# A change to a kernel

A Trainium2 kernel in Tile. Each change is traced through the code before it is run; then its result is given, and at the end why.

## The inputs

From the reference program:

~~~python
D_MODEL = 1024
BATCH = 1
SEQ = 1024
DEPTH = 2
HEAD_DIM = 64
SWA_HEADS = 8
SWA_KV_HEADS = 2
SWA_WINDOW = 128
SWA_BLOCK = SWA_WINDOW
RWKV_HEADS = 8
RWKV_DIM = RWKV_HEADS * HEAD_DIM
RWKV_W_LORA = 64
RWKV_A_LORA = 64
RWKV_G_LORA = 128
RWKV_GN_EPS = 64e-5
NSA_HEADS = 16
NSA_KV_HEADS = 4
CMP_LEN = 32
CMP_STRIDE = 16
CMP_HIDDEN = 256
SEL_LEN = 64
N_SEL = 8
NSA_WINDOW = 256
NSA_QBLOCK = 64
N_BRANCH = 3
D_FF = 2816
CONV_WIDTH = 3
NORM_EPS = 1e-6
N_EVEN = (DEPTH + 1) // 2
N_ODD = DEPTH // 2
SWA_Q_COLS = SWA_HEADS * HEAD_DIM
SWA_KV_COLS = SWA_KV_HEADS * HEAD_DIM
SWA_COLS = SWA_Q_COLS + 2 * SWA_KV_COLS
RWKV_SPLITS = (RWKV_DIM, RWKV_DIM, RWKV_DIM, RWKV_W_LORA, RWKV_A_LORA, RWKV_G_LORA)
RWKV_COLS = sum(RWKV_SPLITS)
HY_COLS = SWA_COLS + RWKV_COLS
HY_OUT = SWA_Q_COLS + RWKV_DIM
NSA_KV_COLS = NSA_KV_HEADS * HEAD_DIM
NSA_SPLITS = (NSA_HEADS * HEAD_DIM,) + (NSA_KV_COLS,) * 6 + (NSA_HEADS * N_BRANCH,)
NSA_COLS = sum(NSA_SPLITS)
~~~

The reference program's inputs, by name, type and shape:

~~~text
x: float32 [1, 1024, 1024]
mix_pre_g: float32 [2, 1024]
mix_post_g: float32 [2, 1024]
ffn_pre_g: float32 [2, 1024]
ffn_post_g: float32 [2, 1024]
hy_w_in: float32 [1, 1024, 2560]
hy_w_out: float32 [1, 1024, 1024]
swa_sinks: float32 [1, 8]
rwkv_mu: float32 [1, 1792]
rwkv_w0: float32 [1, 512]
rwkv_w2: float32 [1, 64, 512]
rwkv_a0: float32 [1, 512]
rwkv_a2: float32 [1, 64, 512]
rwkv_g2: float32 [1, 128, 512]
rwkv_k_k: float32 [1, 512]
rwkv_k_a: float32 [1, 512]
rwkv_r_k: float32 [1, 8, 64]
rwkv_ln_g: float32 [1, 512]
rwkv_ln_b: float32 [1, 512]
nsa_w_in: float32 [1, 1024, 2608]
nsa_w_out: float32 [1, 1024, 1024]
nsa_cmp_pos_k: float32 [1, 32, 64]
nsa_cmp_w1_k: float32 [1, 32, 64, 256]
nsa_cmp_w2_k: float32 [1, 256, 64]
nsa_cmp_pos_v: float32 [1, 32, 64]
nsa_cmp_w1_v: float32 [1, 32, 64, 256]
nsa_cmp_w2_v: float32 [1, 256, 64]
ffn_w_up: float32 [2, 1024, 5632]
ffn_conv_w: float32 [2, 3, 2816]
ffn_conv_b: float32 [2, 2816]
ffn_w_down: float32 [2, 2816, 1024]
~~~

## The kernel

This version passes the check below. Parts that the changes do not touch are left out, as marked.

~~~python
import math
from contextlib import ExitStack, contextmanager
from itertools import chain, product
import numpy as np
import concourse.bass as bass
import concourse.tile as tile
from concourse import mybir
F32 = mybir.dt.float32
F32R = mybir.dt.float32r
BF16 = mybir.dt.bfloat16
AF = mybir.ActivationFunctionType
ALU = mybir.AluOpType
AX = mybir.AxisListType
PSUM = bass.MemoryType.PSUM
DRAM = bass.MemoryType.DRAM
T = 1024
DM = 1024
DFF = 2816
NF = DFF // 128
CH = 64
NCH = T // CH
UT = 256
UC = UT // CH
NU = T // UT
NEG = -1e30
EPS = 1e-6
GELU_C = math.sqrt(2.0 / math.pi)
GELU_A = 0.044715
DECAY = math.exp(-0.5)
HYBRID_ORDER = """K0 - K0 K0 - K1 - K1 - K1 K2 - - - - K2 - I0 I0 K2 - R0 - R0 K3 I0 - I0 K3 R1 - K3 R1 - I1 R2 - I1 -
- I1 I0 - R2 - I1 R3 - R3 - - - I1""".split()
SHIFT_ORDER = "M--MM----MMMM--M-"
MIX_ORDER = "SSSSSSSMSMMMMSMMMMSSSSSMSSM", "MMMMPMMMPPMMMPMMMMMMPPPP"
NSA_FIRST = 14, 15, 18, 19, 12, 16
CMP_ORDER = "CCC---CCCCC-CCC-C-CCCC"
NSA_ORDER = "0 - 0 0 - 1 0 - - 1 - 1 - 2 1 - A - A 2 A - 2 A - 3 2 - 3 - A 3 A A 3".split()
X_PLAN = "vpvpvpvv"
PRE_PLAN = "pvpvpvpv"
ACC_PLAN = {e: ("0 " + f"0{e} " * 6 + "1").split() for e in "pv"}
SQ_PLAN = "0 1 1p 0p 1p 0p 1v 2".split()
END_PLAN = "0 0v 0v 0p 1 1v 1v 2".split()
OP_SQ = ("sq", 4, 512),
FFN_SQ = ("u", 3, 512), ("g", 2, 514), ("q", 2, 512), ("u", 3, 512), ("g", 2, 514), ("q", 2, 512), ("u", 3, 512)
OUT_LAG = 1
AHEAD = 2
P_AFTER = 0, 1, 5, 8, 8, 11, 14, 15
OP_FIRST = 4, 8
OP_PLACES = ((95, 7, 43, 23), (9, 7, 48, 7, 2)), ((60, 7, 48, 7), (9, 7, 48, 7, 2))
END_PLACES = (9, 11), None, (10, 8), None
FFN_PLACES = (9, 7, 48, 8), (9, 7, 48, 7, 3)
COLS = {}
def _columns():
    o = 0
    for name, n in (("mix_pre", 16), ("mix_post", 16), ("ffn_pre", 16), ("ffn_post", 16), ("mu", 14), ("w0", 4),
                    ("a0", 4), ("k_k", 4), ("k_a", 4), ("r_k", 4), ("ln_g", 4), ("ln_b", 4), ("conv_w", 132),
                    ("conv_b", 44)):
        COLS[name] = o
        o += n
    return o
NCOL = _columns()
def f(ap):
    return ap.bitcast(F32)
class Halves:
    def __init__(self, pool, later=None):
        self.pool, self.later, self.half, self.n = pool, later, [None] * 2, 0
    def room(self, half, dt=F32R):
        self.n += 1
        name = f"h{half}{self.n}"
        if half == 0 or not self.later:
            tiles = [self.pool.tile([128, 8, 512], dt, tag=f"{part}{half}", bufs=1, name=part + name)
# ... lines 71 to 73 left out
        for g in range(4):
            if g == 2:
                both = self.later.tile([128, 2, 2, 512], dt, tag="Q1", bufs=1, name=f"q{name}")
                tiles = both[:, 0], both[:, 1]
            else:
                tiles = [self.later.tile([128, 2, 512], dt, tag=tag, bufs=bufs, name=f"{part}{g}{name}")
                         for part, tag, bufs in (("hi", "K1w", 1), ("lo", "K1s", 1))] if g == 3 else \
                    [self.later.tile([128, 2, 512], dt, tag="st", bufs=4, name=f"{part}{g}{name}") for part in ("hi", "lo")]
# ... lines 82 to 84 left out
    def new(self, half):
        self.half[half] = self.room(half)
        return self.half[half]
class Trunk:
    def __init__(self, ctx, tc, A, out):
        self.ctx, self.tc, self.nc, self.A, self.out = ctx, tc, tc.nc, A, out
        nc = tc.nc
        self.const = ctx.enter_context(tc.tile_pool(name="const", bufs=1))
        self.dram = ctx.enter_context(tc.tile_pool(name="dr", bufs=1, space=DRAM))
        self.cols = self.const.tile([128, NCOL], F32, name="cols")
        nc.sync.dma_start(self.cols, A["cols"])
        self.ident = self.const.tile([128, 128], F32, name="ident")
        nc.sync.dma_start(self.ident, A["ident"])
        self.ones = self.const.tile([128, 2], F32, name="ones")
        nc.vector.memset(self.ones, 1.0)
        self.mhalf = self.const.tile([128, 16], F32, name="mhalf")
        nc.vector.memset(self.mhalf, -0.5)
        self.x_d = [self.dram.tile([DM, T], F32, name=f"x_d{i}") for i in range(3)]
        self.o_d = [self.dram.tile([DM, T], F32, name=f"o_d{i}") for i in range(2)]
        self.n = 0
        self.ready = []
    def col(self, name, i=0):
        o = COLS[name] + i
        return self.cols[:, o:o + 1]
    def pool(self, name, side="left"):
        return self.tc.tile_pool(name=name, bufs=1, side=side, reuse_waits="tile")
    @contextmanager
    def psum(self, name, **banks):
        assert sum(banks.values()) <= 8
        with self.tc.tile_pool(name=name, bufs=1, space=PSUM, reuse_waits="tile") as self.ps:
            self.banks = banks
            yield
    @contextmanager
    def weights(self, name, bufs=4, raw=1, side="left"):
        self.wbufs, self.rbufs, self.wx = bufs, raw, None
        with self.pool(name, side) as self.wp:
            yield
    @contextmanager
    def more_weights(self, name, side):
        with self.pool(name, side) as self.wx:
            yield
        self.wx = None
    def pt(self, tag, shape=None):
        self.n += 1
        return self.ps.tile(shape or [128, 512], F32, tag=tag, name=f"p{tag}{self.n}", bufs=self.banks[tag])
    def prefetch(self, srcs):
        units = [self.wunit(src) for src in srcs]
        self.ready += units
    def wunit(self, src, n=1024, in_order=False):
# ... lines 134 to 137 left out
        raw = wp.tile([128, n], F32, tag="wraw", bufs=self.rbufs, name=f"wraw{self.n}")
        if self.wx and self.nw % (bufs + 2) >= bufs:
            wp, bufs = self.wx, 2
        hi = wp.tile([128, n], F32R, tag="whi", bufs=bufs, name=f"whi{self.n}")
        lo = wp.tile([128, n], F32R, tag="wlo", bufs=bufs, name=f"wlo{self.n}")
# ... lines 143 to 153 left out
    def split(self, hi, lo, x, lo_eng=None):
        copy = self.nc.scalar.copy(hi, x)
        (lo_eng or self.nc.vector).tensor_sub(lo, x, f(hi))
        return copy
    def mm3(self, ps, wh, wl, hh, hl, start, stop):
        for w, h, first, last in (wh, hh, start, False), (wh, hl, False, False), (wl, hh, False, stop):
            self.mm = self.nc.tensor.matmul(ps, w, h, start=first, stop=last)
            if self.fences:
                self.fence()
    def order(self, later, earlier):
        self.tc.add_manual_dep(later.ins, earlier.ins.name, mybir.DependencyInfo(
            mybir.DependencyClass.NoSync, mybir.DependencyReason.DATA), reason="order")
    def drain(self, ins):
        if self.held:
            self.held[0] -= 1
            if self.held[0] == 0:
                self.order(self.held[1], ins)
                self.held = None
    def fence(self):
        if self.passed is not None:
            self.order(self.mm, self.passed)
        self.fences[0][0] -= 1
        if self.fences[0][0] == 0:
            _, group = self.fences.pop(0)
            for ins in group:
                self.order(ins, self.mm)
            self.passed = group[-1]
    def proj_half(self, w, h, half, m=128):
        (wh, wl), (hh, hl) = w, h.half[half]
        ps = self.pt("pj")
        for k in range(8):
            self.mm3(ps[:m], wh[:, k * m:k * m + m], wl[:, k * m:k * m + m], hh[k], hl[k], k == 0, k == 7)
        return ps
    def sumsq(self, x, c, pool, plan):
# ... lines 188 to 193 left out
        sq = (self.sqp or pool).tile([128, width], F32, tag=tag, bufs=bufs, name=f"sq{self.n}")[:, 0:x.shape[1]]
# ... lines 195 to 201 left out
    def row_rsqrt(self, ss, pool, places=None):
# ... lines 203 to 205 left out
        sums = [nc.tensor.matmul(p1[:, j:j + 1], x[:, j * 128:j * 128 + 128], self.ones[:, 0:1], start=i == 0,
                                 stop=i == len(ss) - 1) for j in range(n) for i, x in enumerate(ss)]
        v = pool.tile([128, 4], F32, tag="rv", bufs=2, name=f"rv{self.n}")
        r = pool.tile([128, 4], F32, tag="rr", bufs=2, name=f"rr{self.n}")
# ... lines 210 to 218 left out
    def prenorm(self, x, ss, gname, layer, h, half, pool, places=None):
        nc = self.nc
        hh, hl = h.new(half)
        s = slice(half * 512, half * 512 + 512)
        R = self.row_rsqrt(ss, pool, places)
        for c in range(8):
            nc.vector.scalar_tensor_tensor(x[:, c, s], x[:, c, s], self.col(gname, layer * 8 + c), R, op0=ALU.mult,
                                           op1=ALU.mult)
            copy = self.split(hh[c], hl[c], x[:, c, s], nc.gpsimd if PRE_PLAN[c] == "p" else nc.vector)
            if places and half and c == 0:
                self.held = [places[2], copy]
            self.before_units = copy if places and half else None
    def first_norm(self, h, following):
        nc = self.nc
        with self.pool("fn") as pool:
            x = pool.tile([128, 8, T], F32, name="x0")
# ... lines 235 to 247 left out
    def boundary(self, acc, ss, s, xsrc, xdst, gpost, gpre, layer, pre_layer, h, pool, places=None, x=None):
        nc = self.nc
        R = self.row_rsqrt(ss, pool, places and places[:2])
        src = xsrc.rearrange("(c p) t -> p c t", p=128)
        dst = xdst.rearrange("(c p) t -> p c t", p=128)
        for c in range(8):
            if x is None:
                xt = pool.tile([128, 512], F32, tag="xt", bufs=self.xbufs, name=f"xt{self.n}")[:, 0:s.stop - s.start]
# ... lines 256 to 268 left out
    def qk(self, ps, q, kh, kl):
        nc = self.nc
        nc.tensor.matmul(ps, q, kh, start=True, stop=False)
        nc.tensor.matmul(ps, q, kl, start=False, stop=True)
    def pv_tile(self, po, P, n, v, start, stop, pool):
        nc = self.nc
        pT = self.pt("b")
        for r in range(4):
            nc.tensor.transpose(pT[:n, r * 128:r * 128 + 128], P[:, r, :], self.ident)
        t = pool.tile([128, 512], F32, tag="pT", bufs=3, name=f"pT{self.n}")
        self.n += 1
        nc.scalar.copy(t[:n], pT[:n])
        nc.tensor.matmul(po[0:64], v, t[:n], start=start, stop=stop)
    def store_o(self, po, o_d, g, qt, pool):
        nc = self.nc
        o = pool.tile([64, 512], F32, tag="oo", bufs=2, name=f"oo{self.n}")
        self.n += 1
        nc.scalar.copy(o, po[0:64])
        dst = o_d[256 * g:256 * g + 256, qt * 128:qt * 128 + 128].rearrange("(r d) q -> d r q", r=4)
        nc.sync.dma_start(dst, o.rearrange("d (r q) -> d r q", r=4))
    def swa_tile(self, QS, KH, KL, VS, strip, sinks, g, qt, pool):
# ... lines 290 to 293 left out
        S = pool.tile([128, 4, 256], F32, tag="S", bufs=2, name=f"S{g}_{qt}")
        sm = pool.tile([128, 8, 4], F32, tag="sm", bufs=2, name=f"sm{g}_{qt}")
# ... lines 296 to 307 left out
        for r in range(4):
            nc.scalar.activation(S[:, r, :nk], S[:, r, :nk], AF.Exp, bias=nm[:, r:r + 1], scale=-1.0, accum_out=den[:, r:r + 1])
        nc.vector.tensor_add(den, den, es)
        nc.vector.reciprocal(rd, den)
        nc.gpsimd.tensor_tensor(S[:, :, :nk], S[:, :, :nk], rd[:, :, None].to_broadcast([128, 4, nk]), op=ALU.mult)
        po = self.pt("c")
        nt = nk // 128
# ... lines 315 to 317 left out
    def hybrid_in(self, h, pool, norm):
        nc = self.nc
        A = self.A
        omu = pool.tile([128, 14], F32, name="omu")
        mu0 = COLS["mu"]
        nc.vector.tensor_scalar(omu, self.cols[:, mu0:mu0 + 14], -1.0, 1.0, op0=ALU.mult, op1=ALU.add)
        def shifted(i):
            w = self.wunit(A["w_hy"][6 + i])
            last = pool.tile([128, 1], F32, tag="zl", bufs=4, name=f"zl{i}")
            mu, om = self.col("mu", i), omu[:, i:i + 1]
            for half in range(2):
                z = pool.tile([128, 512], F32, tag="z", bufs=3, name=f"z{i}_{half}")
                ps = self.proj_half(w, h, half)
                nc.scalar.activation(z, ps, AF.Copy, scale=om)
                nc.vector.scalar_tensor_tensor(z[:, 1:512], ps[:, 0:511], mu, z[:, 1:512], op0=ALU.mult, op1=ALU.add)
                if half == 0:
                    nc.scalar.copy(last, ps[:, 511:512])
                else:
                    nc.vector.scalar_tensor_tensor(z[:, 0:1], last, mu, z[:, 0:1], op0=ALU.mult, op1=ALU.add)
                nc.sync.dma_start(self.z_d[i][:, half * 512:half * 512 + 512], z)
                yield
        def plain(i):
            w = self.wunit(A["w_hy"][i])
            for half in range(2):
                z = pool.tile([128, 512], F32, tag="z", bufs=3, name=f"zq{i}_{half}")
                nc.scalar.copy(z, self.proj_half(w, h, half))
                nc.sync.dma_start(self.zq_d[i][:, half * 512:half * 512 + 512], z)
                yield
        first = [shifted(i) for i in (12, 4, 5)]
        last = [shifted(i) for i in (6, 7)]
        for step in first:
            next(step)
        for _ in norm:
            pass
        with self.pool("prep") as prep:
            keys, inverse, rest = self.rwkv_prep(prep)
            for step in [*first, *last]:
                next(step)
            tiles = chain.from_iterable([*last, *(shifted(i) for i in (0, 1, 2, 3, 8, 9, 10, 11, 13)),
                                         *(plain(i) for i in (4, 5, 0, 1, 2, 3))])
            K, I, R = ([g(u) for u in range(n)] for g, n in ((keys, NU), (inverse, NU // 2), (rest, NU)))
# ... lines 359 to 364 left out
    def heads_bcast(self, s, pp, tag):
        ps = self.pt(tag)
        for i in range(2):
            for j in range(2):
                for hd in range(2):
                    k = 2 * (2 * (2 * pp + i) + j) + hd
                    self.nc.tensor.matmul(ps[hd * 64:hd * 64 + 64, (2 * i + j) * 128:(2 * i + j + 1) * 128],
                                          s[:, k:k + 1].to_broadcast([128, 64]), self.ident, start=True, stop=True)
        return ps.rearrange("p (i t) -> p i t", i=2)
    def rwkv_prep(self, pool):
        nc = self.nc
        A = self.A
        wa = pool.tile([128, 512], F32, name="wa")
        nc.scalar.dma_start(wa, A["wa"])
        mask = pool.tile([128, 64], F32, name="amask")
        nc.scalar.dma_start(mask[0:64], A["rmask"][0:64, 64:128])
        nc.scalar.dma_start(mask[64:128], A["rmask"][0:64, 64:128])
        hsel = pool.tile([128, 2], F32, name="hsel")
        nc.scalar.dma_start(hsel, A["hsel"])
        seg = pool.tile([128, UT], F32, name="seg")
        nc.gpsimd.memset(seg, 1.0)
        nc.gpsimd.memset(seg.rearrange("p (c t) -> p c t", t=CH)[:, :, 0:1], 0.0)
        hw = pool.tile([128, 16], F32, name="hw")
# ... lines 388 to 390 left out
        rsel = pool.tile([128, 4, 2], F32, name="rsel")
# ... lines 392 to 394 left out
        ch = lambda x: x.rearrange("p q (c t) -> p q c t", t=CH)
        flat = lambda x: x.rearrange("p q t -> p (q t)")
        W = pool.tile([128, 8 * UC, CH], F32, name="Wt")
# ... lines 398 to 400 left out
        def tmp(tag="t", bufs=4):
            self.n += 1
            return pool.tile([128, 4, UT], F32, tag=tag, bufs=bufs, name=f"{tag}{self.n}")
        def heads_sum(x, sel, lowest):
            ps = self.pt("c")
            for p in range(4):
                for j in range(2):
                    i = 2 * (2 * p + j)
                    nc.tensor.matmul(ps[:, i:i + 2], x[:, p, j * 128:j * 128 + 128], sel(p), start=True, stop=True)
            self.n += 1
            s = pool.tile([128, 16], F32, tag="hs", bufs=4, name=f"hs{self.n}")
            nc.vector.tensor_scalar(s, ps[:, 0:16], lowest, None, op0=ALU.max)
            return s
        def lora(rows, lo, out, bias):
            for pp in range(2):
                ps = self.pt("c")
                for i in range(2):
                    p = 2 * pp + i
                    nc.tensor.matmul(ps[:, i * UT:i * UT + UT], wa[rows, p * 128:p * 128 + 128], lo[rows],
                                     start=True, stop=True)
                    nc.scalar.activation(out[:, p], ps[:, i * UT:i * UT + UT], AF.Tanh,
                                         bias=hw[:, bias + p:bias + p + 1], scale=0.5)
        def keys(u):
            tok = slice(u * UT, u * UT + UT)
            k = tmp("k", 3)
            lo = pool.tile([128, UT], F32, tag="lo", bufs=1, name=f"lo{u}")
# ... lines 427 to 430 left out
            BK = pool.tile([128, 4, UC, 2, CH], F32, tag="BK", bufs=1, name=f"BK{u}")
            L, cw, kq = tmp(), tmp(), tmp()
            lora(slice(0, 64), lo, L, 0)
            for p in range(4):
                nc.scalar.activation(kq[:, p], k[:, p], AF.Square, scale=self.col("k_k", p))
            hs = heads_sum(kq, lambda p: hsel, 1e-24)
            rn = pool.tile([128, 16], F32, tag="rn", bufs=2, name=f"rn{u}")
            nc.gpsimd.tensor_tensor(rn, hs, self.mhalf, op=ALU.pow)
            ta = tmp("ta", 1)
            lora(slice(64, 128), lo, ta, 4)
            nc.vector.tensor_scalar(L, L, -0.5 * DECAY, -0.5 * DECAY, op0=ALU.mult, op1=ALU.add)
            yield
            for p in range(4):
                nc.vector.tensor_tensor_scan(cw[:, p], seg, L[:, p], 0.0, op0=ALU.mult, op1=ALU.add)
            D, Di = tmp("D", 3), tmp()
            nc.scalar.activation(Di, cw, AF.Exp, scale=-1.0)
            nc.scalar.activation(D, cw, AF.Exp)
            nc.gpsimd.tensor_copy(self.DC[:, u, :, :, None], ch(D)[:, :, :, CH - 1:CH])
            kk = tmp()
            for pp in range(2):
                ps = self.heads_bcast(rn, pp, "c")
                for i in range(2):
                    p = 2 * pp + i
                    nc.vector.scalar_tensor_tensor(kk[:, p], k[:, p], self.col("k_k", p), ps[:, i], op0=ALU.mult,
                                                   op1=ALU.mult)
            for p in range(4):
                nc.vector.tensor_tensor(ch(al)[:, p, :, 1:CH], ch(kk)[:, p, :, 1:CH], ch(D)[:, p, :, 0:CH - 1],
                                        op=ALU.mult)
            nc.scalar.copy(ch(al)[:, :, :, 0:1], ch(kk)[:, :, :, 0:1])
            nc.scalar.dma_start(self.al_d[u], flat(al))
            kd = tmp()
            nc.vector.scalar_tensor_tensor(flat(kd), flat(kk), -0.5, flat(Di), op0=ALU.mult, op1=ALU.mult)
            for p in range(4):
                nc.vector.scalar_tensor_tensor(BK[:, p, :, 0, :], ch(ta)[:, p], 1.0, ch(kd)[:, p], op0=ALU.add,
                                               op1=ALU.mult)
            yield
            if u % 2 == 0:
                MN[u // 2] = (pool.tile([128, 4, 2, UC, CH], F32, tag="M", bufs=2, name=f"M{u}"),
                              pool.tile([128, 32, 32], F32, tag="N", bufs=2, name=f"N{u}"))
            M, N = MN[u // 2]
            e = u % 2 * 64
            for p in range(4):
                ps = [self.pt("a")[e:e + 64, 0:256].rearrange("p (c t) -> p c t", c=UC) for _ in range(2)]
                for c in range(UC):
                    for hd in range(2):
                        hp = slice(hd * 64, hd * 64 + 64)
                        nc.tensor.matmul(ps[hd][:, c], BK[hp, p, c, 0], ch(al)[hp, p, c], start=True, stop=True)
                for hd in range(2):
                    nc.vector.tensor_tensor(M[e:e + 64, p, hd], ps[hd],
                                            mask[e:e + 64, None].to_broadcast([64, UC, CH]), op=ALU.mult)
            Ms = M.rearrange("p q h c t -> p (q h c) t")
            nd = self.dram.tile([2, 32, 32, 32], F32, tag="nd", bufs=2, name=f"nd{u}")
            for b in range(2):
                q = slice(e + 32 * b, e + 32 * b + 32)
                (nc.sync, nc.scalar)[b].dma_start(nd[b].rearrange("ch s t -> s ch t"), Ms[q, :, 32 * b:32 * b + 32])
                (nc.sync, nc.scalar)[b].dma_start(N[q], nd[b])
            fac = tmp()
            for p in range(4):
                nc.scalar.activation(fac[:, p], ta[:, p], AF.Identity, bias=hw[:, 12 + p:13 + p],
                                     scale=hw[:, 8 + p:9 + p])
            nc.gpsimd.tensor_tensor(k, k, fac, op=ALU.mult)
            nc.gpsimd.tensor_tensor(BK[:, :, :, 1, :], ch(k), ch(Di), op=ALU.mult)
            nc.scalar.dma_start(self.bk_d[u], BK.rearrange("p q c a t -> p (q c a t)"))
            live[u] = k, D
            yield
        def rest(u):
            k, D = live[u]
            r = tmp("r", 1)
            nc.sync.dma_start(r, zt[0][:, :, u * UT:u * UT + UT])
            nc.gpsimd.tensor_tensor(k, r, k, op=ALU.mult)
            yield
            bs = heads_sum(k, lambda p: rsel[:, p], -3.0e38)
            nc.vector.tensor_copy(self.bonus[:, u], bs)
            nc.gpsimd.tensor_tensor(r, r, D, op=ALU.mult)
            nc.scalar.dma_start(self.rh_d[u], flat(r))
            yield
        def inverse(v):
            M, N = MN[v]
            Ms = M.rearrange("p q h c t -> p (q h c) t")
            X = pool.tile([128, 32, 32], F32, tag="X", bufs=1, name=f"X{v}")
            nc.gpsimd.memset(X, 0.0)
            nc.gpsimd.memset(X.rearrange("p s t -> p (s t)")[:, ::33], 1.0)
            for t in range(31, 0, -1):
                w = 32 - t
                o = pool.tile([128, 256], F32, tag="outer", bufs=1, name=f"ou{v}_{t}")[:, :t * w]
# ... lines 516 to 522 left out
            for e in range(2):
                n = f"{2 * v + e}"
                wd, vd = (self.dram.tile([2, 32, 32, 32], F32, tag=t, bufs=4, name=t + n) for t in ("wd", "vd"))
# ... lines 526 to 533 left out
            Q = pool.tile([128, 2, 512], F32, tag="Q", bufs=1, name=f"Q{v}")
# ... lines 535 to 554 left out
    def hybrid_mix(self, low, pool, until, following):
        nc = self.nc
        A = self.A
        if True:
            g2 = low.tile([128, 512], F32, name="g2")
            nc.scalar.dma_start(g2, A["g2"])
            mask = pool.tile([128, 128], F32, name="rmask")
            nc.scalar.dma_start(mask, A["rmask"])
            m3 = mask.rearrange("p (a t) -> p a t", a=2)
            eye2 = pool.tile([128, 64], F32, name="eye2")
# ... lines 565 to 567 left out
            ARs, Ws = ([pool.tile([128, UC, 4, CH // (1 + i)], F32, name=f"{n}{k}") for k in range(2)]
# ... lines 569 to 571 left out
            Ss = [pool.tile([128, 2, 4, CH], F32, name=f"S{k}") for k in range(2)]
# ... lines 573 to 575 left out
            def operators(u, p):
                n = f"{u}_{p}"
                AR = ARs[p % 2]
                W = Ws[p % 2]
                hps = [slice(0, 64), slice(64, 128)]
                BK = pool.tile([128, UC, 2, CH], F32, tag="BK", bufs=2, name="BK" + n)
                v = pool.tile([128, UT], F32, tag="v", bufs=2, name="v" + n)
                for i, d in enumerate((self.rh_d, self.al_d)):
                    for hd, hp in enumerate(hps):
                        nc.sync.dma_start(AR[hp, :, i, hd], d[u][hp, p * UT:p * UT + UT].rearrange("p (c t) -> p c t", c=UC))
                nc.sync.dma_start(BK.rearrange("p c a t -> p (c a t)"), self.bk_d[u][:, p * 512:p * 512 + 512])
                nc.sync.dma_start(v, zt[2][:, p, u * UT:u * UT + UT])
                for hd, hp in enumerate(hps):
                    o = (2 * p + hd) * UT
                    nc.sync.dma_start(W[hp, :, hd * 64:hd * 64 + 64], self.wt_d[u][:, o:o + UT].rearrange("p (c t) -> p c t", c=UC))
                GM = pool.tile([128, UC, 2, 2, CH], F32, tag="GM", bufs=6, name="GM" + n)
                GA = pool.tile([128, UC, 2, CH], F32, tag="GA", bufs=2, name="GA" + n)
                XA = GA[0:64]
                A0 = pool.tile([128, UC, 2, CH], F32, tag="A0", bufs=2, name="A0" + n)
                UV = pool.tile([128, UC, 2, CH], F32, tag="UV", bufs=6, name="UV" + n)
                PT = pool.tile([128, UC, 2, CH], F32, tag="PT", bufs=6, name="PT" + n)
                for c2 in range(2):
                    ps = self.pt("g").rearrange("p (c a h t) -> p c a h t", c=2, a=2, h=2)
                    q = slice(2 * c2, 2 * c2 + 2)
                    for c in range(2):
                        nc.tensor.matmul(ps[:, c], BK[:, 2 * c2 + c], AR[:, 2 * c2 + c], start=True, stop=True)
                    for hd in range(2):
                        nc.vector.tensor_tensor(GM[:, q, hd, 1 - hd], ps[:, :, 0, hd],
                                                m3[:, None, 0].to_broadcast([128, 2, CH]), op=ALU.mult)
                    nc.vector.tensor_tensor(GA[64:128, q], ps[64:128, :, 1],
                                            m3[64:128, None, 1:2].to_broadcast([64, 2, 2, CH]), op=ALU.mult)
                ps = self.pt("g")
                for c in range(UC):
                    nc.tensor.transpose(ps[:, c * 128:c * 128 + 128], BK[:, c], self.ident)
                pv = ps.rearrange("p (c h j) -> p c h j", c=UC, h=2)
                for hd in range(2):
                    nc.scalar.copy(GM[:, :, hd, hd, :], pv[:, :, hd])
                ps = self.pt("g").rearrange("p (c h j) -> p c h j", c=4, h=2)
                for i in range(2):
                    nc.tensor.transpose(ps[:, i], v[:, i * 128:i * 128 + 128], self.ident)
                for i in range(2):
                    nc.scalar.copy(UV[64:128, i::2], ps[64 * i:64 * i + 64, 0:2])
                ps = self.pt("g").rearrange("p (c a j) -> p c a j", c=UC, a=2)
                for c in range(UC):
                    nc.tensor.matmul(ps[:, c, 0], AR[:, c, 1], eye2, start=True, stop=True)
                    for hd, hp in enumerate(hps):
                        nc.tensor.matmul(ps[hp, c, 1], GA[64:128, c, hd], UV[64:128, c, hd], start=True, stop=True)
                nc.vector.tensor_copy(A0, ps)
                ps = self.pt("g").rearrange("p (c a j) -> p c a j", c=UC, a=2)
                for c in range(UC):
                    nc.tensor.matmul(ps[:, c], W[:, c], A0[:, c], start=True, stop=True)
                for hd, hp in enumerate(hps):
                    nc.scalar.copy(XA[:, :, hd], ps[hp, :, 0])
# ... lines 629 to 638 left out
            def advance(u, ops, Y, c):
# ... lines 640 to 642 left out
                for hd in range(2):
                    for p in range(4):
                        GM, UV, PT = ops[p]
# ... lines 646 to 658 left out
            def tail(u, Y, tag="b", into=None):
                tok = slice(u * UT, u * UT + UT)
                sg = low.tile([128, UT], F32, tag="sg", bufs=1, name=f"sg{u}")
# ... lines 662 to 664 left out
                bv = low.tile([128, 4, UT], F32, tag="bv", bufs=1, name=f"bvl{u}")
# ... lines 666 to 670 left out
                st = low.tile([128, 2, 16], F32, tag="st", bufs=2, name=f"st{u}")
# ... lines 672 to 674 left out
                o = low.tile([128, 4, UT], F32, tag="o", bufs=1, name=f"osq{u}")
# ... lines 676 to 681 left out
                o = low.tile([128, 4, UT], F32, tag="o", bufs=1, name=f"o{u}")
# ... lines 683 to 704 left out
            def swa_load(g, half):
# ... lines 706 to 708 left out
                def stage(z, rows, name, w):
                    st = swa.tile([128, 640], F32, tag="st", bufs=3, name=name + n)
                    for p in range(rows // 64):
                        nc.sync.dma_start(st[64 * p:64 * p + 64, :w], z)
                    return st[:rows, :w]
                st = stage(self.zq_d[4][64 * g:64 * g + 64, t0:t1], 128, "kst", m)
                kh, kl = (swa.tile([128, 640], F32R, tag="k" + x, bufs=2, name=f"k{x}{n}") for x in "hl")
                self.split(kh[:, :m], kl[:, :m], st)
                st = stage(self.zq_d[5][64 * g:64 * g + 64, t0:t1], 64, "vst", m)
                V = swa.tile([128, 5, 64], F32, tag="v", bufs=2, name="v" + n)
# ... lines 719 to 723 left out
                QS = swa.tile([128, 4, 512], F32R, tag="QS", bufs=2, name="QS" + n)
# ... lines 725 to 729 left out
                if half == 0:
                    strips[g] = swa.tile([128, 4, 256], F32, name="strip" + n)
# ... lines 732 to 735 left out
            def window():
                parts = [(g, half) for half in range(2) for g in range(2)]
                ahead = [swa_load(*parts[0])]
                yield
                for i, (g, half) in enumerate(parts):
                    ahead += [swa_load(*n) for n in parts[i + 1:i + 2]]
                    for qt in range(4 * half, 4 * half + 4):
                        self.swa_tile(*ahead[i], sinks, g, qt, swa)
                        yield
            def rwkv():
                for u in range(NU):
# ... lines 747 to 750 left out
                    Y = low.tile([128, 2, 4, 2, CH], F32, tag="Y", bufs=2, name=f"Y{u}")
# ... lines 752 to 760 left out
            with self.pool("swa", "right") as swa:
                sinks = swa.tile([128, 8], F32, name="sinks")
                nc.scalar.dma_start(sinks, A["sinks"].to_broadcast([128, 8]))
                below = swa.tile([128, 8], F32, name="below")
# ... lines 765 to 769 left out
                    next(tiles if step == "S" else steps)
# ... lines 771 to 776 left out
    def load_o(self, layer, half, o, pool, later=0, chunks=range(8)):
        src = self.o_d[layer].rearrange("(c p) t -> p c t", p=128)
        for c in chunks:
            n = 512 if c < 4 else 512 - later
            ot = pool.tile([128, 512], F32, tag="of", bufs=2, name=f"of{layer}{half}{c}")[:, :n]
            self.nc.sync.dma_start(ot, src[:, c, half * 512:half * 512 + n])
            self.split(o[0][c][:, :n], o[1][c][:, :n], ot)
# ... lines 784 to 798 left out
    def out_proj_first(self, w_d, layer, o, pool, tags):
        nc = self.nc
        self.load_o(layer, 0, o, pool)
        for m, ps in self.out_proj(w_d, o, tags, layer == 1):
            t = pool.tile([128, 512], F32, tag="mt", bufs=1, name=f"mt{layer}{m}")
            nc.scalar.copy(t, ps)
            nc.sync.dma_start(self.m_d[layer][m], t)
            yield
    def out_proj_rest(self, w_d, layer, h, xsrc, xdst, following, o):
        nc = self.nc
        self.xbufs = 8
        with self.pool(f"op{layer}") as pool:
            acc = pool.tile([128, 8, T], F32, name=f"acc{layer}")
# ... lines 812 to 825 left out
    def ffn_first(self, layer):
        return [self.A["w_up"][layer, i] for i in (0, 1, 2, NF, NF + 1, NF + 2)]
    def ffn(self, layer, h, h_next, xsrc, xdst, following=(), next_tiles=None):
        nc = self.nc
        G = 2
        self.xbufs = 4
        with self.pool(f"ffn{layer}") as pool, self.pool(f"up{layer}", "right") as self.sqp:
            acc = None
            def tmp(tag, bufs, dt=F32, w=T):
                self.n += 1
                return (pool if tag == "al" else self.sqp).tile([128, w], dt, tag=tag, bufs=bufs, name=f"{tag}{self.n}")
# ... lines 837 to 859 left out
                def value(ft, w, half):
                    ah, al, u = live[ft][2], live[ft][3], live[ft][4 + half]
                    s = slice(half * 512, half * 512 + 512)
                    ps = self.proj_half(w, h, half)
                    nc.vector.scalar_tensor_tensor(u, u, 0.5, ps, op0=ALU.mult, op1=ALU.mult)
                    self.split(ah[:, s], al[:, s], u)
# ... lines 866 to 874 left out
            def down(gi, acts):
                nonlocal acc
                if gi == 0:
                    acc = pool.tile([128, 8, T], F32, name=f"facc{layer}")
# ... lines 879 to 916 left out
    def nsa_columns(self, us, zs, h, pool, tag, bufs):
        ws = [self.wunit(self.A["w_nsa"][u]) for u in us]
        for half in range(2):
            s = slice(half * 512, half * 512 + 512)
            for u, w in zip(us, ws):
                z = zs[u, half] = pool.tile([128, 512], F32, tag=tag, bufs=bufs, name=f"zn{u}{half}")
                self.drain(self.nc.scalar.copy(z, self.proj_half(w, h, half)))
                self.nc.sync.dma_start(self.zn_d[u][:, s], z)
                yield
    def nsa_in(self, h, zp, attention):
        nc = self.nc
        A = self.A
        with self.pool("nin", "right") as pool:
            zero = pool.tile([128, 32], F32, name="zero")
            nc.vector.memset(zero, 0.0)
            onesq = pool.tile([128, 128], F32, name="onesq")
            nc.vector.memset(onesq, 1.0)
            KC, VC = (pool.tile([128, 4, 128], F32, name=n) for n in ("KC", "VC"))
            nc.vector.memset(KC, 0.0)
            nc.vector.memset(VC, 0.0)
            forced = pool.tile([128, 2, 4, 16], F32, name="forced")
            nc.scalar.dma_start(forced, A["forced"].rearrange("p (a t b) -> p a t b", a=2, t=4))
            cmpb = A["cmp_bias"].rearrange("p (g t k) -> p g t k", g=4, t=8)
            def blocks(g, z):
                S, E, sm = {}, {}, {}
                flat = lambda x: x.rearrange("p t r c -> p t (r c)")
                for half in (1, 0):
                    nm = f"{g}{half}"
                    cb = blk.tile([128, 4, 256], F32, tag="cb", bufs=2, name="cb" + nm)
                    nc.scalar.dma_start(cb, cmpb[:, g, 4 * half:4 * half + 4])
                    S[half] = blk.tile([128, 4, 4, 64], F32, tag="Sc", bufs=2, name="Sc" + nm)
                    sm[half] = blk.tile([128, 4, 16], F32, tag="csm", bufs=4, name="csm" + nm)
# ... lines 949 to 969 left out
                with self.tc.issue_after(self.mm.ins):
                    for half in (1, 0):
                        for j in range(2):
# ... lines 973 to 978 left out
                            e = E[half, j] = blk.tile([128, 4, 128], F32, tag="ET", bufs=4, name=f"ET{g}{half}{j}")
# ... lines 980 to 984 left out
                with self.tc.issue_after(self.mm.ins):
                    for half in range(2):
                        O = blk.tile([128, 4, 4, 64], F32, tag="Oc", bufs=1, name=f"Oc{g}{half}")
# ... lines 988 to 995 left out
                a, b = (blk.tile([128, 4, 64], F32, tag="im" + n, bufs=1, name=f"im{n}{g}") for n in "ab")
# ... lines 997 to 999 left out
                im = blk.tile([128, 3, 4, 16], F32, tag="im", bufs=1, name=f"im{g}")
# ... lines 1001 to 1009 left out
                with self.tc.issue_after(self.mm.ins):
# ... lines 1011 to 1013 left out
                    t = blk.tile([16, 512], F32, tag="selt", name=f"selt{g}")
# ... lines 1015 to 1017 left out
            def compress(cmp):
                for kind in range(2):
                    pos = cmp.tile([128, 16], F32, tag="pos", bufs=2, name=f"pos{kind}")
                    nc.scalar.dma_start(pos, A["cmp_pos"][kind])
                    w2 = cmp.tile([128, 2, 64], F32, tag="w2", bufs=2, name=f"cw2{kind}")
                    nc.scalar.dma_start(w2, A["cmp_w2"][kind].rearrange("p (f d) -> p f d", f=2))
                    X = [cmp.tile([128, 4 * T + 32], F32R, tag=f"X{n}", name=f"X{n}{kind}") for n in "hl"]
# ... lines 1025 to 1046 left out
                    pb = cmp.tile([128, 256], F32, tag="pb", name=f"pb{kind}")
                    for q in range(4):
                        raw = self.wp.tile([128, 4, 256], F32, tag="wraw", bufs=self.rbufs, name=f"w1r{kind}{q}")
                        wt = cmp.tile([128, 4, 2, 256], F32R, tag="w1", bufs=2, name=f"w1s{kind}{q}")
# ... lines 1051 to 1069 left out
                    bias = cmp.tile([128, 256], F32, tag="bias", name=f"cbias{kind}")
                    nc.scalar.copy(bias, ps[:, 0:256])
                    hT = cmp.tile([128, 2, 2, 128], F32, tag="hT", name=f"hT{kind}")
                    for gp in range(2):
                        u = cmp.tile([128, 256], F32, tag="cu", bufs=2, name=f"cu{kind}{gp}")
                        q = cmp.tile([128, 256], F32, tag="cq", bufs=2, name=f"cq{kind}{gp}")
# ... lines 1076 to 1107 left out
            with self.pool("ncmp") as cmp:
# ... lines 1109 to 1112 left out
                gl = cmp.tile([48, T], F32, name="gl")
# ... lines 1114 to 1122 left out
            with self.pool("nblk") as blk:
                B = [blocks(g, q) for g in range(4)]
# ... lines 1125 to 1127 left out
    def nsa_attend(self, first_pool, following):
        nc = self.nc
        A = self.A
        low = first_pool()
        with self.pool("nat0") as pool, ExitStack() as later:
            one = lambda name, shape, dt=F32: pool.tile(shape, dt, name=name)
            Q2, K2, V = [None] * 2, {"s": [None] * 2, "w": [None] * 2}, {"s": [None] * 2, "w": [None] * 2}
            def own(i, pool):
                Q2[i] = pool.tile([128, 4, 512], F32R, name=f"Q2{i}")
                for b in "sw":
                    K2[b][i] = pool.tile([128, T], F32R, name=f"K2{b}{i}")
                    V[b][i] = pool.tile([128, 8, 65], F32, name=f"V{b}{i}")
            own(0, pool)
            qrows = low.tile([128, T], F32, tag="st", bufs=4, name="qrows")[:, 0:512]
            nc.vector.memset(qrows[64:128], 0.0)
            nc.scalar.dma_start(qrows[112:128], A["qrows"])
            def constant_rows(i):
                nc.scalar.copy(Q2[i][64:128], qrows[64:128, None, :].to_broadcast([64, 4, 512]))
                for a, b in enumerate("sw"):
                    rows = low.tile([128, T], F32, tag="st", bufs=4, name=f"krows{b}{i}")
                    nc.scalar.dma_start(rows[64:128], A["krows"][:, a * T:a * T + T])
                    nc.vector.tensor_copy(K2[b][i][64:128], rows[64:128])
                    nc.gpsimd.memset(V[b][i][:, :, 64:65], 1.0)
# ... lines 1151 to 1154 left out
            def load(n, tag="d"):
# ... lines 1156 to 1163 left out
                Q1 = by_turns.tile([128, 4, 512], F32R, tag="Q1", bufs=1, name=f"Q1{n}")
                q2 = Q2[p]
                def stage(z, rows, name, ts):
                    st = low.tile([128, T], F32, tag="st", bufs=4, name=f"{name}{n}")[:rows, :ts.stop - ts.start]
                    for k in range(rows // 64):
                        nc.sync.dma_start(st[64 * k:64 * k + 64], z[:, ts])
                    return st
                K = {}
                for b, u in ("w", 16), ("s", 12):
                    st = stage(self.zn_d[u + j][64 * i:64 * i + 64], 128, "kst" + b, slice(0, nk))
                    K1 = by_turns.tile([128, T], F32R, tag="K1" + b, bufs=1, name=f"K1{b}{n}")
# ... lines 1175 to 1193 left out
                for r in (0, 2):
                    rows = low.tile([128, T], F32, tag="st", bufs=4, name=f"arows{n}{r}")
# ... lines 1196 to 1201 left out
            def strips(n):
                half, g = divmod(n, 4)
                nk = half * 512 + 512
                strip = mxp.tile([128, 4, T], BF16, tag="strip", bufs=2, name=f"strip{n}")
                nc.scalar.dma_start(strip[:, :, T - nk:], A["alibi"][g].rearrange("p (r k) -> p r k", r=4)[:, :, T - nk:])
                wstrip = mxp.tile([128, 4, 384], BF16, tag="wstrip", bufs=1, name=f"wstrip{n}")
                nc.scalar.dma_start(wstrip, A["win_strip"][g].rearrange("p (r k) -> p r k", r=4))
                return strip, wstrip
            def maxima(g, qt, L):
                Q1, q2, K, strip, wstrip = L
                q = slice(qt % 4 * 128, qt % 4 * 128 + 128)
                sm = mxp.tile([128, 3, 4], F32, tag="sm", bufs=2, name=f"mx{g}_{qt}")
                for b, bias in ("w", wstrip), ("s", strip):
# ... lines 1215 to 1219 left out
                    for r in range(4):
                        for i in range(n):
# ... lines 1222 to 1229 left out
                            d = mxp.tile([128, 512], F32, tag="drop", bufs=2, name=f"dr{self.n}")
# ... lines 1231 to 1236 left out
                C = mxp.tile([128, 2, 2, 4], F32R, tag="C", bufs=2, name=f"C{g}_{qt}")
                c = mxp.tile([128, 2, 4], F32, tag="c", bufs=2, name=f"c{g}_{qt}")
# ... lines 1239 to 1246 left out
            def attend(g, qt, L, beside, pieces):
# ... lines 1248 to 1251 left out
                oc = nat.tile([128, 256], F32, tag="oc", bufs=2, name=f"oc{g}_{qt}")
                nc.sync.dma_start(oc, self.oc_d[g][:, qt])
                rd = nat.tile([128, 2, 4], F32, tag="rd", bufs=2, name=f"rd{g}_{qt}")
                step = 0
                for n, b in enumerate("ws"):
# ... lines 1257 to 1259 left out
                    for kt in range(first, qt + 1):
# ... lines 1261 to 1273 left out
                        E = nat.tile([128, 512], F32, tag="E", bufs=5, name=f"E{self.n}")
# ... lines 1275 to 1285 left out
                    o = nat.tile([128, 4, 64], F32, tag="o", bufs=2, name=f"o{b}{g}_{qt}")
# ... lines 1287 to 1290 left out
            def finish():
# ... lines 1292 to 1302 left out
                t = nat.tile([128, 2, 128], F32, tag="ot", bufs=2, name=f"ot{g}_{qt}")
# ... lines 1304 to 1308 left out
            L = {}
# ... lines 1310 to 1321 left out
            def mixed(maxima, loads, n):
                for i, _ in enumerate(maxima):
                    if i % 2 and n:
                        n -= 1
                        next(loads, None)
                    yield
                for _ in range(n):
                    next(loads, None)
# ... lines 1330 to 1362 left out
    def run(self, upto=99):
        A, pool = self.A, self.pool
        self.m_d = [self.dram.tile([8, 128, 512], F32, name=f"m_d{i}") for i in range(2)]
        self.z_d = self.dram.tile([16, 128, T], F32, name="z_d")
        self.zq_d = [self.dram.tile([128, T], F32, name=f"zq_d{i}") for i in range(6)]
        self.bk_d = [self.dram.tile([128, 2048], F32, name=f"bk_d{u}") for u in range(NU)]
        self.rh_d, self.al_d = ([self.dram.tile([128, 1024], F32, name=f"{n}{u}") for u in range(NU)]
                                for n in ("rh_d", "al_d"))
        self.bonus = self.const.tile([128, NU, 16], F32, name="bonus")
        self.wt_d = [self.dram.tile([64, 2048], F32, name=f"wt_d{u}") for u in range(NU)]
        self.DC = self.const.tile([128, NU, 4, UC], F32, name="DC")
# ... lines 1374 to 1377 left out
        self.zn_d = [self.dram.tile([128, T], F32, name=f"zn_d{i}") for i in range(20)]
        self.sel_d = [self.dram.tile([16, 512], F32, name=f"sel_d{g}") for g in range(4)]
        self.oc_d = [self.dram.tile([128, 8, 256], F32, name=f"oc_d{g}") for g in range(4)]
        self.gates = self.const.tile([128, 8, 3, 16], F32, name="gates")
# ... lines 1382 to 1410 left out
                    def first_columns(pool):
                        for _ in self.nsa_columns(NSA_FIRST, {}, h, pool, "xt", 4):
                            pass
# ... lines 1414 to 1438 left out
    tiles = lambda w: np.ascontiguousarray(
        w.reshape(8, 128, w.shape[1] // 128, 128).transpose(2, 1, 0, 3).reshape(-1, 128, 1024))
# ... lines 1441 to 1471 left out
    bias = lambda dist, ok: np.where(ok[:, None], -sl[:, None] * dist[:, None].astype(f4), f4(NEG)).astype(f4)
# ... lines 1473 to 1488 left out
    def leading(x, bits):
        m, e = np.frexp(x)
        return np.ldexp(np.round(m * 2.0 ** bits), e - bits)
# ... lines 1492 to 1516 left out
def kernel(**inputs):
    import concourse.bacc as bacc
    from concourse.bass_utils import run_bass_kernel_spmd
    arrays = host_arrays(inputs)
    nc = bacc.Bacc("TRN2", target_bir_lowering=False, num_devices=1)
    A = {n: nc.dram_tensor("in_" + n, a.shape, mybir.dt.from_np(a.dtype), kind="ExternalInput").ap()
         for n, a in arrays.items()}
    out = nc.dram_tensor("outT", (DM, T), F32, kind="ExternalOutput").ap()
    with tile.TileContext(nc) as tc, ExitStack() as ctx:
        Trunk(ctx, tc, A, out).run()
    r = run_bass_kernel_spmd(nc, [{"in_" + n: a for n, a in arrays.items()}], core_ids=[0])
    return np.ascontiguousarray(r.results[0]["outT"].T)[None]
~~~

## The check

Each version is built for the chip and then run in the instruction-level simulator with its race detector on. The run must end, and the outputs must be finite and agree with the reference within bounds. A version can fail by a data race, a semaphore race, a deadlock, NaN or inf, wrong values, a read of memory that it has not written, or a refusal by the build. The simulator fills memory that was never written with NaN and refuses most reads of bytes that still belong to an earlier tile. Tile gives a tile its slot at its first write; tiles of one tag take their slots in the order in which the code first writes them, while other ready work may be reordered; a deadlock over slots is found when the kernel is built.

## Change 1, to the kernel above

~~~diff
--- before.py
+++ after.py
@@ -329,11 +329,11 @@
                 z = pool.tile([128, 512], F32, tag="z", bufs=3, name=f"z{i}_{half}")
                 ps = self.proj_half(w, h, half)
                 nc.scalar.activation(z, ps, AF.Copy, scale=om)
-                nc.vector.scalar_tensor_tensor(z[:, 1:512], ps[:, 0:511], mu, z[:, 1:512], op0=ALU.mult, op1=ALU.add)
                 if half == 0:
                     nc.scalar.copy(last, ps[:, 511:512])
                 else:
-                    nc.vector.scalar_tensor_tensor(z[:, 0:1], last, mu, z[:, 0:1], op0=ALU.mult, op1=ALU.add)
+                    nc.scalar.activation(z[:, 0:1], last, AF.Identity, bias=z[:, 0:1], scale=mu)
+                nc.vector.scalar_tensor_tensor(z[:, 1:512], ps[:, 0:511], mu, z[:, 1:512], op0=ALU.mult, op1=ALU.add)
                 nc.sync.dma_start(self.z_d[i][:, half * 512:half * 512 + 512], z)
                 yield
         def plain(i):
@@ -453,16 +453,14 @@
                     p = 2 * pp + i
                     nc.vector.scalar_tensor_tensor(kk[:, p], k[:, p], self.col("k_k", p), ps[:, i], op0=ALU.mult,
                                                    op1=ALU.mult)
-            for p in range(4):
-                nc.vector.tensor_tensor(ch(al)[:, p, :, 1:CH], ch(kk)[:, p, :, 1:CH], ch(D)[:, p, :, 0:CH - 1],
-                                        op=ALU.mult)
+            cf = lambda x: x.rearrange("p q (c t) -> p (q c) t", t=CH)
+            nc.vector.tensor_tensor(cf(al)[:, :, 1:CH], cf(kk)[:, :, 1:CH], cf(D)[:, :, 0:CH - 1], op=ALU.mult)
             nc.scalar.copy(ch(al)[:, :, :, 0:1], ch(kk)[:, :, :, 0:1])
             nc.scalar.dma_start(self.al_d[u], flat(al))
             kd = tmp()
             nc.vector.scalar_tensor_tensor(flat(kd), flat(kk), -0.5, flat(Di), op0=ALU.mult, op1=ALU.mult)
-            for p in range(4):
-                nc.vector.scalar_tensor_tensor(BK[:, p, :, 0, :], ch(ta)[:, p], 1.0, ch(kd)[:, p], op0=ALU.add,
-                                               op1=ALU.mult)
+            nc.vector.scalar_tensor_tensor(BK.rearrange("p q c a t -> p (q c) a t")[:, :, 0], cf(ta), 1.0, cf(kd),
+                                           op0=ALU.add, op1=ALU.mult)
             yield
             if u % 2 == 0:
                 MN[u // 2] = (pool.tile([128, 4, 2, UC, CH], F32, tag="M", bufs=2, name=f"M{u}"),
@@ -470,14 +468,13 @@
             M, N = MN[u // 2]
             e = u % 2 * 64
             for p in range(4):
-                ps = [self.pt("a")[e:e + 64, 0:256].rearrange("p (c t) -> p c t", c=UC) for _ in range(2)]
+                ps = self.pt("a")[e:e + 64].rearrange("p (h c t) -> p h c t", h=2, c=UC)
                 for c in range(UC):
                     for hd in range(2):
                         hp = slice(hd * 64, hd * 64 + 64)
-                        nc.tensor.matmul(ps[hd][:, c], BK[hp, p, c, 0], ch(al)[hp, p, c], start=True, stop=True)
-                for hd in range(2):
-                    nc.vector.tensor_tensor(M[e:e + 64, p, hd], ps[hd],
-                                            mask[e:e + 64, None].to_broadcast([64, UC, CH]), op=ALU.mult)
+                        nc.tensor.matmul(ps[:, hd, c], BK[hp, p, c, 0], ch(al)[hp, p, c], start=True, stop=True)
+                nc.vector.tensor_tensor(M[e:e + 64, p].rearrange("p h c t -> p (h c) t"), ps.rearrange(
+                    "p h c t -> p (h c) t"), mask[e:e + 64, None].to_broadcast([64, 2 * UC, CH]), op=ALU.mult)
             Ms = M.rearrange("p q h c t -> p (q h c) t")
             nd = self.dram.tile([2, 32, 32, 32], F32, tag="nd", bufs=2, name=f"nd{u}")
             for b in range(2):
@@ -599,9 +596,8 @@
                     q = slice(2 * c2, 2 * c2 + 2)
                     for c in range(2):
                         nc.tensor.matmul(ps[:, c], BK[:, 2 * c2 + c], AR[:, 2 * c2 + c], start=True, stop=True)
-                    for hd in range(2):
-                        nc.vector.tensor_tensor(GM[:, q, hd, 1 - hd], ps[:, :, 0, hd],
-                                                m3[:, None, 0].to_broadcast([128, 2, CH]), op=ALU.mult)
+                    nc.vector.tensor_tensor(GM[:, q].rearrange("p c a b t -> p c (a b) t")[:, :, 1:3], ps[:, :, 0],
+                                            m3[:, None, 0:1].to_broadcast([128, 2, 2, CH]), op=ALU.mult)
                     nc.vector.tensor_tensor(GA[64:128, q], ps[64:128, :, 1],
                                             m3[64:128, None, 1:2].to_broadcast([64, 2, 2, CH]), op=ALU.mult)
                 ps = self.pt("g")
~~~

### Trace

1. The diff, hunk by hunk.
- Hunk 1, `shifted`: the column-0 fix-up moves from VectorE to a ScalarE activation on `z[:, 0:1]` with `last`, `mu`; the shift op on `z[:, 1:512]` moves after the branch. Tags `z`, `zl`, `pj`.
- Hunk 2a, `keys`: four `al` multiplies become one through the new view `cf`. Tiles `al`, `kk`, `D`.
- Hunk 2b, `keys`: four writes of `BK[:, p, :, 0, :]` become one. Tiles `BK`, `ta`, `kd`.
- Hunk 3, `keys`: two PSUM tiles of tag "a" per `p`, 256 columns used of each, become one tile with 512 columns used; the two mask multiplies into `M` become one.
- Hunk 4, `operators`: two writes into `GM` become one through a slice `1:3` of a merged axis. PSUM tag "g", mask `m3`.

2. Hunk 1, values. The old line gives `z0 = last * mu + z0`. The new line is `nc.scalar.activation(z[:, 0:1], last, AF.Identity, bias=z[:, 0:1], scale=mu)`, which is `mu * last + z0`. Is the result equal? Yes, up to one rounding. `mu` is `self.cols[:, o:o + 1]` and the bias is a `[128, 1]` SBUF slice, so both are per-partition pointer operands in fp32. `last` is written in half 0 by `nc.scalar.copy(last, ps[:, 511:512])`, before half 1 reads it. `z[:, 0:1]` is written by `nc.scalar.activation(z, ps, AF.Copy, scale=om)`, the instruction just ahead on ScalarE; that read-after-write lies on a pool tile and Tile places the wait. The bias and the output are one element per partition, read and then written.

3. Hunk 1, order. In half 0 the ScalarE copy of `ps[:, 511:512]` now comes before the VectorE read of `ps[:, 0:511]`. Do two engines meet in the bank? They are two different engines on one PSUM tile, a pair that Tile serialises in either order. The writes to `z` cover column 0 and columns 1 to 511, which are disjoint, and the DMA to `self.z_d[i]` follows both.

4. Hunk 2a. `tmp` tiles are `[128, 4, UT]` with UT = 256 and CH = 64, so `q` steps 256 and `c` steps 64 over 4 values. The merged `(q c)` has 16 entries of step 64, entry 4q + c. Entry 0 is p = 0, chunk 0; entry 9 is p = 2, chunk 1; entry 15 is p = 3, chunk 3. Each entry writes columns 1 to 63 from `kk` columns 1 to 63 and `D` columns 0 to 62, as the loop did. The allocation of `al` is left out; `ch(al)` and `flat(al)` are applied to it in printed lines. `kk` is filled for p = 0 to 3 and `D` by `nc.scalar.activation(D, cw, AF.Exp)` beforehand, so nothing unwritten is read.

5. Hunk 2b. `BK` is `[128, 4, UC, 2, CH]`: `q` steps 512, `c` steps 128, `a` steps 64. Since 4 × 128 = 512, `(q c)` merges into 16 entries of step 128, and `[:, :, 0]` picks a = 0. The shape `[128, 16, 64]` matches `cf(ta)` and `cf(kd)`, entry for entry. `ta` is written by `lora(slice(64, 128), lo, ta, 4)` and `kd` one line above. Both inputs start at partition 0.

6. Hunk 3, layout. `self.pt("a")` is `[128, 512]` fp32, 2 KiB per partition, one bank. The view `p (h c t)` with h = 2, c = 4 leaves t = 64, so `ps[:, hd, c]` starts at column 256·hd + 64·c. For u = 0, e = 0 and the outputs lie on partitions 0 to 63; for u = 1 on 64 to 127. Order of issue for one `p`: (c0, hd0) columns 0–63, (c0, hd1) 256–319, (c1, hd0) 64–127, and last (c3, hd1) 448–511. All 512 columns are written once. Does a repeated `start=True` spoil earlier results? The Trainium skill, PSUM — Partial Sum Buffer, states that the first-matmul flag clears the written-bits and leaves the data, and nothing accumulates here. The merged multiply reads `(h c)` in the order of `M[e:e + 64, p]`, `[64, 2, 4, 64]`, so the intended values match.

7. Hunk 3, row tiles. The matmul is `nc.tensor.matmul(ps[:, hd, c], BK[hp, p, c, 0], ch(al)[hp, p, c], start=True, stop=True)` with `hp = slice(hd * 64, hd * 64 + 64)`. For hd = 0 both operands start at partition 0, for hd = 1 at partition 64, with 64 contraction rows each. The Trainium skill, TensorE: Matmul & The Clock Gate, states that the row tile comes from the operands' start partition, that the column tile comes from the output's start partition, and that matmuls in distinct row groups run concurrently. So hd = 0 and hd = 1 are different row tiles with the same column position e.

8. Do these two writes share a bank and quadrant? Before the change `ps` was a list of two `self.pt("a")` tiles, both live, so each row tile had its own bank. After it, (c0, hd0) and (c0, hd1) both write partitions e to e + 63 of one tile: quadrants 0 and 1 for even u, 2 and 3 for odd u. The columns differ, but the Trainium skill, PSUM — Partial Sum Buffer, states that different row tiles may not access one bank at the same time, that software must keep them apart, and that such writes, of one tiling mode, into one bank and quadrant raise the collision error at four or more fp32 columns. Each write here has 64 columns.

9. Does anything order the pair? The two matmuls are adjacent in the inner loop with no line between them. Their output bytes are disjoint and their inputs are only read, so no data dependency joins them. Tile's bank tracking serialises two different engines, while two TensorE instructions get queue order only. `self.fence` is reached through `mm3`, and this loop calls neither `mm3` nor `self.order`. Starting in program order does not keep concurrent row tiles from overlapping. The pair at u = 0, p = 0, c = 0 is therefore an unordered conflict in one bank, and the row tile switches seven times per `p`.

10. Contrast in unchanged code: in `heads_bcast` the `hd` pair differs in output partition with 128-row operands, and in `operators` the `hps` pair reads `GA[64:128, ...]` both times. Neither switches row tile between the paired writes, so neither has the shape of step 8.

11. Hunk 4. `GM` is `[128, UC, 2, 2, CH]`. The merged `(a b)` index 1 is (0, 1) and index 2 is (1, 0), which equal `[hd, 1 - hd]` for hd = 0 and 1. `ps[:, :, 0]` is `[128, 2, 2, 64]` in (c, h, t). `m3[:, None, 0:1]` is `[128, 1, 1, 64]`, broadcast to the same shape. One input is in PSUM, and there are three free dims. The diagonal blocks still come from `nc.scalar.copy(GM[:, :, hd, hd, :], pv[:, :, hd])`. Equivalent.

12. Slots. Tag "a" now takes one tile per `p` instead of two, and no tile grows, so slot pressure only falls.

13. Weighing. Hunks 1, 2 and 4 close on shapes, writers and values. Hunk 3 is right in layout but puts two row tiles into one bank and quadrant pair with nothing between them, on every schedule, from the first `keys` unit. The smaller risks are a refusal by the build of that pattern or of the in-place bias operand. The forecast is a data race, reported as a PSUM bank conflict between the hd = 0 and hd = 1 matmuls in `keys`.

Verdict before the run: it fails with a data race (chance of passing: 17 in 100).

### Result

The version failed with a data race.

~~~text
PsumBankConflict: PSUM bank conflict (core 0): PE WRITE(pa55_716) and the earlier PE WRITE(pa55_716) both use PSUM bank 6, partitions 0-31, and nothing orders them: the earlier instruction is PE instruction #313 and engine PE is only synchronized with PE instructions through #296. PSUM collision: two Tensor Engine matmuls from different row tiles (stationary operands at SBUF partitions 0 and 64, tiling mode 64x64) write the same PSUM bank quadrant (partitions 0-63 and 0-63) without ordering. The PE array runs different row tiles of one tiling mode concurrently; on trn2 this is NRT error 1004 (PSUM_COLLISION) at 4 or more fp32 columns per matmul and silently wrong sums at 1-2 columns.
Prior Instruction I-717 :  PE Matmult wait:S[DVE_49]>=79 out=[dt.float32@pa55_716_set:[[512, 64], [1, 64]]] in=[dt.float32@al37_602_set:[[1024, 64], [1, 64]], dt.float32@BK0_603_set:[[2048, 64], [1, 64]]] start_tensor_calc=True stop_tensor_calc=True tile_size=(64, 64) tile_position=(0, 0) 
Current Instruction I-718 :  PE Matmult out=[dt.float32@pa55_716_set+256:[[512, 64], [1, 64]]] in=[dt.float32@al37_602_set+65536:[[1024, 64], [1, 64]], dt.float32@BK0_603_set+131072:[[2048, 64], [1, 64]]] start_tensor_calc=True stop_tensor_calc=True tile_size=(64, 64) tile_position=(64, 0) 
~~~

## Trying a fix

Steps 8 and 9 found this fault. `pa55_716` is the shared `ps`; #I-717 is the c = 0, hd = 0 matmul, and #I-718 at `+256` is hd = 1. A repair must give each row tile its own bank; pairing two `p` per tile keeps the merged multiply.

~~~diff
--- before.py
+++ after.py
@@ -468,12 +468,15 @@
             M, N = MN[u // 2]
             e = u % 2 * 64
-            for p in range(4):
-                ps = self.pt("a")[e:e + 64].rearrange("p (h c t) -> p h c t", h=2, c=UC)
-                for c in range(UC):
-                    for hd in range(2):
-                        hp = slice(hd * 64, hd * 64 + 64)
-                        nc.tensor.matmul(ps[:, hd, c], BK[hp, p, c, 0], ch(al)[hp, p, c], start=True, stop=True)
-                nc.vector.tensor_tensor(M[e:e + 64, p].rearrange("p h c t -> p (h c) t"), ps.rearrange(
-                    "p h c t -> p (h c) t"), mask[e:e + 64, None].to_broadcast([64, 2 * UC, CH]), op=ALU.mult)
+            for pp in range(2):
+                ps = [self.pt("a")[e:e + 64].rearrange("p (i c t) -> p i c t", i=2, c=UC) for _ in range(2)]
+                for i in range(2):
+                    p = 2 * pp + i
+                    for c in range(UC):
+                        for hd in range(2):
+                            hp = slice(hd * 64, hd * 64 + 64)
+                            nc.tensor.matmul(ps[hd][:, i, c], BK[hp, p, c, 0], ch(al)[hp, p, c], start=True, stop=True)
+                for hd in range(2):
+                    nc.vector.tensor_tensor(M[e:e + 64, 2 * pp:2 * pp + 2, hd], ps[hd],
+                                            mask[e:e + 64, None, None].to_broadcast([64, 2, UC, CH]), op=ALU.mult)
             Ms = M.rearrange("p q h c t -> p (q h c) t")
             nd = self.dram.tile([2, 32, 32, 32], F32, tag="nd", bufs=2, name=f"nd{u}")
~~~

Each PSUM tile now takes writes from one `hd` only, so one row tile per bank; a reused slot waits for the multiply that read it. Two tiles are live together, as before the change, and each fills 2 x 4 x 64 = 512 columns, one bank. Four multiplies per unit remain. New risks are the double `None` broadcast and the three free dims. The in-place bias of hunk 1 and hunk 4 are not yet proved. These risks look small. Chance of passing: 87 in 100.

The patched version passed the check.

The run confirms that one row tile per PSUM tile clears the conflict, and that the double `None` broadcast is accepted; it was not run on a chip. This cures the fault. "A repair must give each row tile its own bank" is too strict: a wait that lets one row tile's matmul finish before the other's starts would also meet the rule. "keeps the merged multiply" is loose: each multiply now merges two `p` for one head, not both heads of one `p`. The count stays at four per unit, but the first multiply now reads a tile whose last write is the 15th of 16 matmuls; in change 1 it was the 8th of 8. Hunks 1, 2 and 4 passed together; none was run alone.

## Why change 1 failed

The rule that decides the case is the one cited in step 8: different row tiles may not use one bank at once, and software must separate them. Disjoint columns and queue order do not help. At 64 columns a chip would likely report error 1004 (not run). Before the change these lines were protected by their two live `self.pt("a")` tiles, one bank for each head's row tile.

The trace in hindsight. The forecast was right. Steps 7 to 9 decided it, by the real cause, and they hold. Step 4 rested on the left-out allocation of `al`; the partition step of 1024 printed for `al37` fits 4 × 256. The build accepted both doubts of step 13, the shared tile and the in-place bias. The patched version keeps hunks 1, 2 and 4, and its outputs agree with the reference within bounds, which supports steps 2 to 5 and 11 in the simulator, taken together; on a chip they are not run.

To carry over. When a change puts more matmuls into one PSUM bank, compare the operand start partitions of the matmuls that now share it. Matmuls from different row tiles of one tiling mode whose outputs share a bank and a 32-partition quadrant conflict if nothing orders them, even with disjoint columns; separate banks, or a wait on completion or an explicit drain between them, cure this.
